# A change to a kernel

A Trainium2 kernel in raw Bass. Each change is traced through the code before it is run; then its result is given, and at the end why.

## The inputs

From the reference program:

~~~python
D_MODEL = 1024
BATCH = 1
SEQ = 256
DEPTH = 1
MIX_WIDTH = D_MODEL
HYENA_WIDTH = MIX_WIDTH // 2
HYENA_ORDER = 2
HYENA_GROUPS = 8
SHORT_CONV_WIDTH = 3
FILTER_EMB_DIM = 33
FILTER_BANDS = (FILTER_EMB_DIM - 1) // 2
FILTER_HIDDEN = 64
DECAY_TARGET = 1e-2
FAST_DECAY_PCT = 0.3
SLOW_DECAY_PCT = 1.5
ATTN_WIDTH = MIX_WIDTH - HYENA_WIDTH
ATTN_HEADS = 4
ATTN_HEAD_DIM = ATTN_WIDTH // (2 * ATTN_HEADS)
Q_BLOCK = 128
HYENA_COLS = (HYENA_ORDER + 1) * HYENA_WIDTH
IN_COLS = HYENA_COLS + 3 * ATTN_WIDTH
N_EXPERTS = 16
EC_CAPACITY_FACTOR = 2
EXPERT_FF = 2816
NORM_EPS = 1e-6
DEPTH_2 = 2
D_FF = 2816
PLE_DIM = 256
CONV_WIDTH = 3
CONV_CH = 512
S5_CH = 512
S5_GROUP = 16
S5_GROUPS = S5_CH // S5_GROUP
S5_STATE = 64
AB_IN = 3 * CONV_CH + S5_CH
N_HEADS = 8
HEAD_DIM = 128
N_KV_HEADS = 2
IDX_HEADS = 8
IDX_DIM = 64
TOPK_MAX = 256
C_SIZES = (N_HEADS * HEAD_DIM, N_KV_HEADS * HEAD_DIM, N_KV_HEADS * HEAD_DIM,
           IDX_HEADS * IDX_DIM, IDX_DIM, IDX_HEADS)
def setup_inputs(seed=0):
    out = dict(first_inputs(seed))
    for name, value in second_inputs(seed + 1).items():
        if name != "x":
            out[name + "_2"] = value
    return out
def setup_inputs(seed=0):
    import zlib
    import numpy as np
    out = dict(_drawn_inputs(seed))
    spreads = {}
    factors = {'filt_freq': 2.883,
     'hyena_norm_g': 3.883,
     'lambda_k1': 3.225,
     'lambda_k2': 2.883,
     'subln_g': 4.519,
     'ffn_norm_g': 4.702,
     'final_norm_g': 8.278,
     's5_lam_re_2': 64.0,
     's5_lam_im_2': 64.0,
     's5_log_dt_2': 64.0,
     's5_b_re_2': 64.0,
     's5_b_im_2': 64.0,
     's5_c_re_2': 64.0,
     's5_c_im_2': 64.0,
     's5_b_glu_2': 64.0,
     's5_w_glu_2': 2.764}
    for name, (base, spread) in spreads.items():
        noise = np.random.default_rng([zlib.crc32(name.encode()), seed]).standard_normal(out[name].shape)
        drawn = base * np.exp(spread * noise) if base else spread * noise
        out[name] = jnp.asarray(drawn.astype(out[name].dtype))
    for name, factor in factors.items():
        out[name] = (out[name] * factor).astype(out[name].dtype)
    return out
~~~

## The kernel

This version passes the check below. Parts that the changes do not touch are left out, as marked.

~~~python
import math
from contextlib import ExitStack
import numpy as np
import concourse.bass as bass
from concourse import mybir
F32 = mybir.dt.float32
F32R = mybir.dt.float32r
I32 = mybir.dt.int32
ALU = mybir.AluOpType
ACT = mybir.ActivationFunctionType
AX = mybir.AxisListType.X
P = 128
S = 256
ST = S // P
D = 1024
DK = D // P
EPS = 1e-6
HY = 512
HC = HY // P
# ... lines 20 to 23 left out
HEADS, DH = 4, 64
# ... lines 25 to 39 left out
S5G, S5C, S5N = 32, 16, 64
# ... lines 41 to 44 left out
SLOT = 3072
SLOTS = 8
WIDE = 12
FIRST_WIDE = DK + 3
WIDE_USES = 3 * DK * NE
# ... lines 50 to 55 stand in the diff
FIX = {}
_at = 0
for _n, _w in [("ident", P), ("ones", P), ("ones0", P), ("group_mean", P), ("mask_b", 2), ("mask_c", 2), ("seed1", P), ("seed2", P), ("slot_no", CAP),
# ... lines 59 to 66 left out
R0 = HT0 + DK * S
# ... lines 68 to 73 left out
HIGHS = 6
class InOrder:
# ... lines 76 to 78 left out
        self.engine = engine
        return self
    def __call__(self, instruction):
        self.count += 1
        instruction.then_inc(self.done, 1)
        self.engine.wait_ge(self.done, self.count)
class Ring:
    def __init__(self):
        self.marks = [0] * WIDE
        self.last = [-1] * WIDE
        self.mark = {}
        self.freed = {}
    @staticmethod
    def slot_of(n):
        if FIRST_WIDE <= n < FIRST_WIDE + WIDE_USES:
            return (n - FIRST_WIDE + FIRST_WIDE % SLOTS) % WIDE
        if FIRST_NARROW <= n < FIRST_NARROW + NARROW_USES:
            return (n - FIRST_NARROW) % NARROW
        return n % SLOTS
# ... lines 98 to 100 left out
        self.mark[n] = self.marks[s]
        self.freed[n] = self.last[s] + 1
        self.last[s] = n
# ... lines 104 to 110 left out
class Stage:
    def __init__(self, tensor, scalar, vector, gpsimd=None):
        self.tensor, self.scalar, self.vector = tensor, scalar, vector
        self.gpsimd = gpsimd or (lambda pool: None)
# ... lines 115 to 122 left out
def meet(k, name, engine, i):
    engine.drain().then_inc(k.passed[name], 1)
    for other in ENGINES:
        if other != name:
            engine.wait_ge(k.passed[other], i + 1)
def setup(nc, stack):
    k = Core()
    k.nc = nc
    base = -(-nc.sbuf_base // 32) * 32
    place = lambda name, at, shape, dt: nc.alloc_sbuf_tensor_at(name, shape, dt, offset=base + 4 * at)
    at_arena, at_work = SLOTS * SLOT, SLOTS * SLOT + ARENA
    k.ring = place("ring", 0, [P, SLOTS * SLOT], F32)
    k.arena = place("arena", at_arena, [P, ARENA], F32)
    k.work = place("work", at_work, [P, WORK], F32)
# ... lines 137 to 141 left out
    k.w_low = place("w_low", 0, [P, SLOTS * SLOT // D, DK, P], F32R)
    k.w_high = place("w_high", at_work + 6144, [P, HIGHS, DK, P], F32R)
    k.hT_low = place("hT_low", at_arena + HT0, [P, DK, S], F32R)
    k.hT_high = place("hT_high", at_arena + R0 + 7168, [P, DK, S], F32R)
    k.gate_high = [place(f"gate_high{i}", at_work + 4096 * i, [P, DK // 2, D], F32R) for i in range(2)]
# ... lines 147 to 152 stand in the diff
    k.begin = {}
    k.h_splits = k.w_splits = k.w_highs = 0
    made = {}
    def sem(name):
        if name not in made:
            made[name] = stack.enter_context(nc.semaphore(name))
        return made[name]
    k.sem = sem
    k.vector_order, k.pool_order = InOrder(sem("vector_order")), InOrder(sem("pool_order"))
    k.slot_ready = [k.sem(f"slot_ready{i}") for i in range(WIDE)]
    k.ready = lambda n: k.slot_ready[Ring.slot_of(n)]
    k.slot_freed = k.sem("slot_freed")
    k.use = Ring()
    k.passed = {name: k.sem(f"{name}_passed") for name in ENGINES}
    k.x = k.arena[:, X0:X0 + ST * D].rearrange("p (t d) -> p t d", t=ST)
    k.hT = k.arena[:, HT0:HT0 + DK * S].rearrange("p (k s) -> p k s", k=DK)
# ... lines 169 to 171 left out
def fix(k, name):
    a, w = FIX[name]
    return k.arena[:, a:a + w]
def slot(k, n, width=SLOT):
    s = Ring.slot_of(n)
    if s >= SLOTS:
        return k.work[:, (s - SLOTS) * SLOT:(s - SLOTS) * SLOT + width]
    return k.ring[:, s * SLOT:s * SLOT + width]
def area(core, at, width, /, **shape):
    return view(core.arena[:, R0 + at:R0 + at + width], **shape)
def work(core, at, width, /, **shape):
    return view(core.work[:, at:at + width], **shape)
def view(v, /, **shape):
    if not shape:
        return v
    names = list(shape)
    return v.rearrange(f"p ({' '.join(names)} z) -> p {' '.join(names)} z", **shape)
# ... lines 189 to 201 left out
    step(vector.scalar_tensor_tensor(out=out, in0=n, scalar=-c1, in1=angle, op0=ALU.mult, op1=ALU.add))
    step(vector.scalar_tensor_tensor(out=out, in0=n, scalar=-c2, in1=out, op0=ALU.mult, op1=ALU.add))
    step(vector.scalar_tensor_tensor(out=out, in0=n, scalar=-c3, in1=out, op0=ALU.mult, op1=ALU.add))
# ... lines 205 to 220 left out
    b.taps = area(k, 0, 4096, t=ST, n=4)
    b.mag = area(k, 4096, 1024, b=2)
# ... lines 223 to 231 left out
    b.prods = area(k, 7168, 2048, n=4), work(k, 9216, 2048, n=4)
# ... lines 233 to 256 left out
POOL_SPLITS = (2, 4, 6)
DVE_SPLITS = tuple(c for c in range(W_IN_TILES) if c not in POOL_SPLITS)
def prologue(k, t, first_out):
    sem = k.sem
# ... lines 261 to 267 left out
    column_done, convolved, copied, centre_put = sem("column_done"), sem("convolved"), sem("copied"), sem("centre_put")
    win_high, win_split, hT_high, hT_split = (sem(f"ffn_{s}") for s in ("w13_high", "w13_split", "h_high", "h_split"))
# ... lines 270 to 277 left out
    mix_put, skip_put, pool_split = sem("mix_put"), sem("skip_put"), sem("pool_split")
    sq_put, ms_done, at_root, at_inverse = sem("sq_put"), sem("ms_done"), sem("at_root"), sem("at_inverse")
    k.h_splits, k.w_splits, k.w_highs = DK, len(DVE_SPLITS), W_IN_TILES
# ... lines 281 to 288 left out
    v_parts = (k.w_high[:, 20 % HIGHS:], k.w_low[:, 20:])
# ... lines 290 to 297 left out
    def raw(c):
        return slot(k, c // 3)[:, (c % 3) * D:(c % 3 + 1) * D].rearrange("p (k f) -> p k f", k=DK)
# ... lines 300 to 424 left out
        def outputs(h):
            pe.wait_ge(aT_put, h + 1)
            for kc in range(ST):
                last = pe.matmul(k.ps[:, 7, 0:S], b.v[:, kc, h * P:(h + 1) * P], b.aT[:, h % 2, kc, :],
                                 start=(kc == 0), stop=(kc == ST - 1))
            last.then_inc(o_done, 1)
        pe.wait_ge(fixed_loaded, 16)
        pe.wait_ge(normed, 2)
        for bank in range(4):
# ... lines 434 to 526 left out
        def put(c):
            act.wait_ge(column_done, c + 1)
            if c < 12:
                act.activation(b.u[:, c, :], k.ps[:, c % 3, 0:S], ACT.Identity, scale=conv_w[:, 12 + c:13 + c],
                               bias=conv_b[:, c:c + 1]).then_inc(centre_put, 1)
            else:
                act.wait_ge(freq_ready, FREQS)
                act.activation(b.qk[:, c - 12, :], k.ps[:, c % 3, 0:S], ACT.Copy).then_inc(copied, 1)
# ... lines 535 to 584 left out
        for i, kk in enumerate(KK_ORDER):
# ... lines 586 to 640 left out
        step = k.vector_order.on(dve)
        def low(c):
            if c in POOL_SPLITS:
                return
            dve.wait_ge(win_high, c + 1)
            dve.tensor_tensor(k.w_low[:, c], raw(c), k.w_high[:, c % HIGHS].bitcast(F32), ALU.subtract).then_inc(win_split, 1)
# ... lines 647 to 683 left out
        def gate(o, c):
            if c == 0:
                dve.wait_ge(gated, HC * o)
            dve.wait_ge(wave_done, HC * o + c + 1)
            dve.wait_ge(skip_put, HC * o + c + 1)
            step(dve.scalar_tensor_tensor(out=z[:, c, :], in0=wave_bank(c), scalar=b.inv[:, 4 * o + c:4 * o + c + 1],
                                          in1=b.zsk[:, c, :], op0=ALU.mult, op1=ALU.add))
            dve.tensor_tensor(z[:, c, :], z[:, c, :], b.u[:, 4 * o + c, :], ALU.mult).then_inc(gated, 1)
# ... lines 692 to 728 left out
        for i, kk in enumerate(KK_ORDER):
# ... lines 730 to 822 left out
        for kk in chunks:
# ... lines 824 to 845 left out
    sem = k.sem
# ... lines 847 to 852 left out
    router_loaded, h_high, h_split = sem("router_loaded"), sem("ffn_h_high"), sem("ffn_h_split")
    h_before = k.h_splits
    k.h_splits = h_before + ST
# ... lines 856 to 868 left out
    slot_of = area(k, 7136, 32, t=ST)
# ... lines 870 to 936 left out
        def scaled(t):
            act.activation(h[:, t, :], k.x[:, t, :], ACT.Copy, scale=m[:, 4 + t:5 + t]).then_inc(r_ready, 1)
            act.activation(h_parts[0][:, t, :], k.x[:, t, :], ACT.Copy, scale=m[:, 4 + t:5 + t]).then_inc(h_high, 1)
# ... lines 940 to 950 left out
        for kk in range(DK):
# ... lines 952 to 955 left out
        step = k.vector_order.on(dve)
# ... lines 957 to 1006 left out
    def gpsimd(pool):
        for t in range(ST):
            pool.wait_ge(r_ready, 2 + t)
            pool.wait_ge(h_high, h_before + t + 1)
            pool.tensor_tensor(h_parts[1][:, t, :], h[:, t, :], h_parts[0][:, t, :].bitcast(F32), ALU.subtract).then_inc(h_split, 1)
# ... lines 1012 to 1014 left out
    sem = k.sem
# ... lines 1016 to 1024 left out
    per = 3 * DK
    mark = [k.use.landing(base + n) for n in range(per)]
# ... lines 1027 to 1055 left out
    def gpsimd(pool):
        with pool.Fori(1, NE) as e:
            pool.wait_ge(gate_up_done, e + 1)
            pool.tensor_copy(xe, k.xin[:, :, bass.ds(e * CAP, CAP)]).then_inc(x_ready, 1)
# ... lines 1060 to 1117 left out
    def scalar(act):
        act.wait_ge(sem("weight_ready"), 2)
        act.dma_start(k.final_g, final_norm_g.partition_broadcast(P)).then_inc(sem("g_loaded"), 16)
        rates.scalar(act)
        with act.Fori(0, NE) as e:
            act.wait_ge(gate_up_done, e + 2)
            for half in range(2):
                act.activation(silu[:, half * FH:(half + 1) * FH], k.ps[:, half, 0:FH], ACT.Silu).then_inc(silu_put, 1)
            act.wait_ge(turned, e + 1)
            act.activation(hidT[:, 0:4, :], k.ps[:, 4, :], ACT.Copy).then_inc(hidT_put, 1)
# ... lines 1128 to 1151 left out
        step = k.vector_order.on(dve)
        for n, bank in enumerate(EARLY_BANKS):
# ... lines 1154 to 1160 left out
    for _ in range(count):
# ... lines 1162 to 1164 left out
        last = pe.matmul(k.ps[:, bank, :], k.weightT[:, q, t * P:(t + 1) * P], k.Y[:, q, half * 512:(half + 1) * 512],
                         start=(q == parts[0]), stop=(q == parts[-1]))
# ... lines 1167 to 1169 left out
        self.k, self.x_put, self.bank = k, k.sem("x_put"), k.sem("x_turned")
# ... lines 1171 to 1183 left out
    def scalar(self, act):
        self.copy(act, lambda out, src: act.activation(out, src, ACT.Copy), (1, 3))
# ... lines 1186 to 1188 left out
    sem = k.sem
# ... lines 1190 to 1202 left out
    def scalar(act):
        act.wait_ge(sem("down_done"), NE)
        k.begin[0].scalar(act)
        act.wait_ge(ms_ready, 3)
        act.activation(m[:, 2:4], m[:, 2:4], ACT.Sqrt).then_inc(root, 1)
        turn.scalar(act)
    def vector(dve):
        step = k.vector_order.on(dve)
# ... lines 1211 to 1224 left out
    def gpsimd(pool):
        k.begin[0].gpsimd(pool)
    return Stage(tensor, scalar, vector, gpsimd)
class NormAndTurn:
    def __init__(self, k, sums_done, sums_before, factor, bank=4, ahead=0, seed=None, behind=None):
        sem = k.sem
        self.bank, self.ahead = bank, ahead
        self.spare = (7, 0) if bank == 4 else (7, 7)
        self.k, self.sums_done, self.sums_before, self.factor = k, sums_done, sums_before, factor
# ... lines 1234 to 1243 left out
    def of(self, t, a, w=1):
# ... lines 1245 to 1283 left out
        write = lambda out, src, g, b: act.activation(out, src, ACT.Identity, scale=g, bias=b)
        last = self.copy(act, write, [(0, 0), (0, 1)])
# ... lines 1286 to 1290 left out
        step = k.vector_order.on(dve)
# ... lines 1292 to 1313 left out
def residual(k, pe, seed, tiles=range(ST)):
    for t in tiles:
        for kk in range(DK):
# ... lines 1317 to 1325 left out
def ffn(k, u, base, slots=SLOTS, beside=None, project=None):
    sem = k.sem
    (h_high, h_split, w13_high, w2_high, w13_split, w2_split, pair_done, silu_put, hidden_put,
     hidden_high, hidden_split, sums_done) = (
        sem(f"ffn_{s}") for s in ("h_high", "h_split", "w13_high", "w2_high", "w13_split", "w2_split", "pair_done", "silu_put", "hidden_put", "hidden_high", "hidden_split",
                                  "sums_done"))
# ... lines 1332 to 1334 left out
    sums = area(k, 4 * S, 2 * S, n=2)
    rest_put, sum_put = sem("ffn_rest_put"), sem("ffn_sum_put")
    bank = lambda c, w: 4 + 2 * (c % 2) + w
    assert R0 + 3072 <= ARENA - PARTS
    before = FC * u
    h_before, w_before, high_before = k.h_splits, k.w_splits, k.w_highs
    k.h_splits, k.w_splits, k.w_highs = h_before + DK, w_before + 2 * FC, high_before + 2 * FC
# ... lines 1342 to 1345 left out
    def raw(c, w):
        return slot(k, base + c)[:, w * D:(w + 1) * D].rearrange("p (k f) -> p k f", k=DK)
    def tensor(pe):
# ... lines 1349 to 1361 left out
        def down(c, e=0):
# ... lines 1363 to 1365 left out
            def part(t, half, i, j):
# ... lines 1367 to 1398 left out
    def pair_low(engine, c, w, e=0):
        engine.wait_ge(w13_high, e * (2 * UNROLL) + (high_before + 2 * c + w + 1))
        engine.tensor_tensor(k.w13[:, c % 2, w, 1], raw(c, w), k.w13[:, c % 2, w, 0].bitcast(F32),
                             ALU.subtract).then_inc(w13_split, 1)
    def first_highs(act):
        for w in range(2):
            pair_high(act, 0, w)
    def first_lows(pool):
        for w in range(2):
            pair_low(pool, 0, w)
    k.begin[u] = Stage(None, first_highs, None, first_lows)
    def scalar(act):
        def down_high(c, e=0):
            if c:
                act.wait_ge(k.slot_freed, e * UNROLL + (base + c - 1))
            act.activation(k.w2[:, c % 2, 0], slot(k, base + c)[:, 2 * D:3 * D], ACT.Copy).then_inc(w2_high, 1)
        def chunk(c, e=0):
            for w in range(2):
                act.wait_ge(pair_done, e * (2 * UNROLL) + (2 * (before + c) + w + 1))
                act.activation(sums[:, w, :], k.ps[:, bank(c, w), S:2 * S], ACT.Copy).then_inc(rest_put, 1)
# ... lines 1419 to 1423 left out
            act.activation(k.hidsplit[:, c % 2, 0], hidden[:, c % 2, :], ACT.Copy).then_inc(hidden_high, 1)
# ... lines 1425 to 1430 left out
        for kk in range(DK):
            act.activation(k.hsplit[:, 0, kk, :], k.hT[:, kk, :], ACT.Copy).then_inc(h_high, 1)
# ... lines 1433 to 1435 left out
        with act.Fori(0, TURNS) as e:
            for c in range(UNROLL):
# ... lines 1438 to 1443 stand in the diff
            dve.wait_ge(w2_high, e * UNROLL + (before + c + 1))
            dve.tensor_tensor(k.w2[:, c % 2, 1], slot(k, base + c)[:, 2 * D:3 * D], k.w2[:, c % 2, 0].bitcast(F32),
                              ALU.subtract).then_inc(w2_split, 1)
        def chunk(c, e=0):
            for w in range(2):
                dve.wait_ge(rest_put, e * (2 * UNROLL) + (2 * (before + c) + w + 1))
                dve.tensor_tensor(sums[:, w, :], sums[:, w, :], k.ps[:, bank(c, w), 0:S], ALU.add).then_inc(sum_put, 1)
# ... lines 1451 to 1456 left out
            dve.tensor_tensor(k.hidsplit[:, c % 2, 1], hidden[:, c % 2, :], k.hidsplit[:, c % 2, 0].bitcast(F32),
                              ALU.subtract).then_inc(hidden_split, 1)
# ... lines 1459 to 1462 left out
        for kk in range(DK):
            dve.wait_ge(h_high, h_before + kk + 1)
            dve.tensor_tensor(k.hsplit[:, 1, kk, :], k.hT[:, kk, :], k.hsplit[:, 0, kk, :].bitcast(F32),
                              ALU.subtract).then_inc(h_split, 1)
# ... lines 1467 to 1473 left out
            chunk(c)
        norm.vector(dve)
# ... lines 1476 to 1481 stand in the diff
    return Stage(tensor, scalar, vector, gpsimd)
def s5_small(k):
    small = fix(k, "small").rearrange("p (n i) -> p n i", n=16)
    return lambda i: small[:, i, :]
class Rates:
    def __init__(self, k):
        self.k, self.sm = k, s5_small(k)
# ... lines 1489 to 1491 left out
    def scalar(self, act):
        sm = self.sm
        act.wait_ge(self.loaded, 16)
        act.activation(self.dt, self.dt, ACT.Exp).then_inc(self.exp1, 1)
        act.wait_ge(self.exp_arg, 1)
        act.activation(sm(2), sm(2), ACT.Exp).then_inc(self.mag_put, 1)
        act.wait_ge(self.sin_arg, 3)
        act.activation(sm(4), sm(4), ACT.Sin).then_inc(self.sin_done, 1)
        act.activation(sm(5), sm(5), ACT.Sin).then_inc(self.sin_done, 1)
    def vector(self, dve):
        step, sm = self.k.vector_order.on(dve), self.sm
# ... lines 1503 to 1506 left out
        dve.tensor_tensor(sm(2), lr, dt, ALU.mult).then_inc(self.exp_arg, 1)
        step(dve.tensor_tensor(sm(3), li, dt, ALU.mult))
        step(range_reduce(step, dve, sm(4), sm(3), sm(5)))
        step(dve.scalar_tensor_tensor(out=sm(5), in0=sm(4), scalar=-1.0, in1=sm(4), op0=ALU.mult, op1=ALU.max))
        dve.tensor_scalar(sm(5), sm(5), -1.0, math.pi / 2, ALU.mult, ALU.add).then_inc(self.sin_arg, 1)
# ... lines 1512 to 1522 left out
        step(dve.tensor_tensor(sm(9), sm(9), sm(10), ALU.add))
        step(dve.tensor_tensor(sm(9), sm(9), sm(6), ALU.mult))
        step(dve.tensor_tensor(sm(10), sm(8), lr, ALU.mult))
# ... lines 1526 to 1555 stand in the diff
                hh = slice(h, h + rows)
                a1, a2 = (a[:, 0:rows * n].rearrange("p (i t) -> p i t", t=n) for a in (m1, m2))
                step(pool.tensor_tensor(a1, cosT[:, hh, 0:n], pr[:, hh], ALU.mult))
                step(pool.tensor_tensor(a2, sinT[:, hh, 0:n], pi[:, hh], ALU.mult))
                step(pool.tensor_tensor(cosT[:, hh, n:2 * n], a1, a2, ALU.subtract))
                step(pool.tensor_tensor(a1, cosT[:, hh, 0:n], pi[:, hh], ALU.mult))
# ... lines 1562 to 1595 stand in the diff
    names = ("bc_turned", "bc_put", "input_done", "v_parts", "v_put", "w_put", "s_put", "s_put_dve", "y_done",
             "gelu_arg", "z_put", "glu_done", "sig_put", "ya_put", "yb_put")
    q = {s: sem(f"s5_{s}") for s in names}
    B = {"column_done": 22, "copied": 10}
# ... lines 1600 to 1620 stand in the diff
        return k.ps[:, 4 + c, 0:S]
    def turn_blocks(pe):
        pe.wait_ge(q["bc_put"], 1)
        for n in range(4):
            for j in range(4):
# ... lines 1626 to 1685 stand in the diff
        pe.wait_ge(q["ya_put"], 2)
        for kk in range(2):
# ... lines 1688 to 1699 left out
        for kk in range(2, 4):
# ... lines 1701 to 1709 left out
        pe.drain().then_inc(k.slot_freed, 3)
        norm.tensor(pe)
# ... lines 1712 to 1725 stand in the diff
        for c in range(4):
            act.wait_ge(q["glu_done"], c + 1)
            act.activation(u[:, c, :], glu_bank(c), ACT.Sigmoid, bias=fix(k, "b_glu")[:, c:c + 1]).then_inc(q["sig_put"], 1)
        act.wait_ge(q["ya_put"], 4)
        act.wait_ge(q["y_done"], 8)
        k.begin[1].scalar(act)
        norm.scalar(act)
    def vector(dve):
        step = k.vector_order.on(dve)
        def gate(j):
            dve.wait_ge(q["copied"], B["copied"] + 4 + 3 * j + 3)
            h, gc, gb, y = gates[:, j, 0, :], gates[:, j, 1, :], gates[:, j, 2, :], mixT[:, j, :]
            step(dve.tensor_tensor(h, h, gc, ALU.mult))
            step(dve.tensor_scalar(y, h, conv_w[:, 8 + j:9 + j], None, ALU.mult))
            step(dve.scalar_tensor_tensor(out=y[:, 1:S], in0=h[:, 0:S - 1], scalar=conv_w[:, 4 + j:5 + j], in1=y[:, 1:S],
                                          op0=ALU.mult, op1=ALU.add))
            step(dve.scalar_tensor_tensor(out=y[:, 2:S], in0=h[:, 0:S - 2], scalar=conv_w[:, j:j + 1], in1=y[:, 2:S],
                                          op0=ALU.mult, op1=ALU.add))
            dve.tensor_tensor(y, y, gb, ALU.mult).then_inc(q["ya_put"], 1)
# ... lines 1745 to 1781 stand in the diff
            dve.wait_ge(q["sig_put"], c + 1)
            dve.tensor_tensor(mixT[:, 4 + c, :], z[:, c, :], u[:, c, :], ALU.mult).then_inc(q["yb_put"], 1)
# ... lines 1784 to 1802 stand in the diff
    n_proj = base + 3
    p_sb = slot(k, n_proj)[:, 2 * D:2 * D + 2 * S].rearrange("p (k s) -> p k s", k=2)
    proj_done = k.sem("ple_proj_done")
    def project(pe, t):
        if t == 0:
            pe.wait_ge(k.ready(n_proj), k.use.mark[n_proj])
# ... lines 1809 to 1815 left out
def ple(k, u, base, project, out=None):
    sem = k.sem
    proj_done, gate_done, sig_put, part_put, turned, x_put, stored = (
        sem(f"ple_{s}") for s in ("proj_done", "gate_done", "sig_put", "part_put", "turned", "x_put", "stored"))
    before = 2 * ST * u
    h_high, h_split, w_high, w_split = (sem(f"ffn_{s}") for s in ("h_high", "h_split", "w13_high", "w13_split"))
    h_before, w_before, high_before = k.h_splits, k.w_splits, k.w_highs
    k.h_splits, k.w_splits, k.w_highs = h_before + DK, w_before + DK, high_before + DK
    low = k.w_low.rearrange("p c k f -> p c (k f)")
    w_parts = lambda kk: (k.gate_high[kk // 4][:, kk % 4], low[:, 3 * Ring.slot_of(base + kk // 3) + kk % 3])
    raw = lambda kk: slot(k, base + kk // 3)[:, (kk % 3) * D:(kk % 3 + 1) * D]
    sig = area(k, 1024, 2048, n=4)
    def tensor(pe):
        project(pe, 1)
        for kk in range(DK):
            pe.wait_ge(h_split, h_before + kk + 1)
            pe.wait_ge(w_split, w_before + kk + 1)
# ... lines 1833 to 1857 left out
        for kk in range(DK):
# ... lines 1859 to 1875 left out
        for kk in range(DK):
# ... lines 1877 to 1895 left out
    def gpsimd(pool):
        if out is None:
            pool.wait_ge(w_split, w_before + DK)
            k.begin[2].gpsimd(pool)
    return Stage(tensor, scalar, vector, gpsimd)
def sparse_attention(k, base, causal, positions):
    sem = k.sem
# ... lines 1903 to 1905 left out
    B = {"column_done": 38, "copied": 26, "sin_arg": 3, "sin_done": 4, "score_done": 2 * HEADS, "score_read": 2 * HEADS, "score_put": HEADS, "exp_done": 4 * HEADS, "p_put": ST * HEADS,
# ... lines 1907 to 1943 left out
    h_high, h_split, w_high, w_split = (sem(f"ffn_{s}") for s in ("h_high", "h_split", "w13_high", "w13_split"))
    POOL_LOWS = {(0, 0): 1, (0, 1): 2, (4, 0): 4, (4, 1): 5, (5, 0): 7}
    h_before, w_before, high_before = k.h_splits, k.w_splits, k.w_highs
    k.h_splits, k.w_splits, k.w_highs = h_before + DK, w_before + 2 * C_SLOTS - len(POOL_LOWS), high_before + 2 * (C_SLOTS - 1)
    low = k.w_low.rearrange("p c k f -> p (c k f)")
# ... lines 1949 to 1952 left out
        at = Ring.slot_of(base + n) * SLOT
# ... lines 1954 to 1961 left out
        part = pr[:, :, c0:c0 + heads * width].rearrange("p t (h d) -> p t h d", d=width)
        t1, t2 = part[:, :, :, 0:half], part[:, :, :, half:2 * half]
# ... lines 1964 to 1977 left out
        def columns(n, between=lambda kk: None):
# ... lines 1979 to 2005 left out
        def index(i):
            t, h = i // IH, i % IH
            if i == 0:
                pe.wait_ge(q["turned_put"], INDEX_TURNS)
            if i >= 4:
                pe.wait_ge(q["relu_put"], i - 3)
            r = ID * (h % 2)
            pe.matmul(k.ps[:, 4 + i % 4, 0:P * (t + 1)], qiT[r:r + ID, h // 2, t * P:(t + 1) * P], kiT[r:r + ID, 0:P * (t + 1)],
                      start=True, stop=True).then_inc(q["index_done"], 1)
# ... lines 2015 to 2043 left out
        def outputs(h):
            pe.wait_ge(q["pT_put"], B["pT_put"] + h + 1)
            if h >= 2:
                pe.wait_ge(q["o_put"], B["o_put"] + h - 1)
            kv = h // (QH // KVH)
            for kc in range(ST):
                last = pe.matmul(k.ps[:, 4 + h % 2, 0:S], v[:, kc, kv * HD:(kv + 1) * HD], pT[:, h % 2, kc, :],
                                 start=(kc == 0), stop=(kc == ST - 1))
            last.then_inc(q["o_done"], 1)
# ... lines 2053 to 2121 left out
        for kk in range(DK):
# ... lines 2123 to 2168 left out
        step = k.vector_order.on(dve)
        def lows(n, half):
            split_low(dve, n, half).then_inc(w_split, 1)
        for kk in range(DK):
# ... lines 2173 to 2182 left out
        step(dve.scalar_tensor_tensor(out=arg[:, 1], in0=arg[:, 0], scalar=-1.0, in1=arg[:, 0], op0=ALU.mult, op1=ALU.max))
# ... lines 2184 to 2243 left out
        step = k.pool_order.on(pool)
# ... lines 2245 to 2263 left out
        step = k.pool_order.on(pool)
# ... lines 2265 to 2273 left out
    def add(new, stage):
        nonlocal loads
        loads += new
        stages.append(stage)
# ... lines 2278 to 2308 left out
def laid_out_second(a):
    def by_state(v):
        v = np.asarray(v)
# ... lines 2312 to 2318 stand in the diff
    glu = np.asarray(a["s5_w_glu_2"][0]).reshape(4, P, CC).transpose(1, 0, 2).reshape(P, 4 * CC)
    s5_slots = [np.concatenate(columns[3 * i:3 * i + 3], 1) for i in range(5)] + [np.concatenate([columns[15], glu], 1)]
# ... lines 2321 to 2352 left out
def program(nc, t, out):
    with ExitStack() as stack:
# ... lines 2355 to 2366 left out
        with nc.Block() as block:
            @block.sync
            def _(sync):
# ... lines 2370 to 2374 left out
            def _(pe):
# ... lines 2376 to 2379 left out
            def _(act):
# ... lines 2381 to 2384 left out
            def _(dve):
# ... lines 2386 to 2389 left out
            def _(pool):
# ... lines 2391 to 2393 left out
def constants():
# ... lines 2395 to 2418 left out
    return {
# ... lines 2420 to 2425 left out
        "mask_c": np.tile(np.kron(np.eye(2, dtype=f32), np.ones((S5C, 1), f32)), (4, 1)),
# ... lines 2427 to 2430 left out
def laid_out(a):
# ... lines 2432 to 2439 left out
    parts.update(attn_g=by_channel(a["attn_norm_g"]), conv_w=by_channel(a["conv_w"]), conv_b=by_channel(a["conv_b"]),
                 skip=by_channel(a["hyena_skip"]), hy_g=by_channel(a["hyena_norm_g"]), subln_g=by_channel(a["subln_g"]),
                 ffn_g=by_channel(a["ffn_norm_g"]), filt=filt, conv_w2=by_channel(a["conv_w_2"]),
                 s5_d=by_channel(a["s5_d_2"]), b_glu=by_channel(a["s5_b_glu_2"]),
# ... lines 2444 to 2452 left out
    tiles = [down[:, g, m * P:(m + 1) * P] if m < FT else np.concatenate([down[:, g, FT * P:], down[:, g + 1, FT * P:]], 1)
             for g, m in DOWN_TILES]
# ... lines 2455 to 2472 left out
~~~

## The check

Each version is built for the chip and then run in the instruction-level simulator with its race detector on. The run must end, and the outputs must be finite and agree with the reference within bounds. A version can fail by a data race, a semaphore race, a deadlock, NaN or inf, wrong values, a read of memory that it has not written, or a refusal by the build. The simulator fills memory that was never written with NaN and refuses most reads of bytes that still belong to an earlier tile.

## Change 1, to the kernel above

~~~diff
--- before.py
+++ after.py
@@ -50,6 +50,7 @@
 FIRST_NARROW = FIRST_WIDE + WIDE_USES
 NARROW = 5
 S5_SLOTS = 6
+S2 = S // 2
 ARENA = 16256
 NARROW_USES = FF // P + S5_SLOTS + 3
 WORK = 12288
@@ -147,6 +148,8 @@
     k.c_high = [place(f"c_high{i}", at_work + at, [P, SLOT], F32R) for i, at in enumerate((0, 5632))]
     k.c_hT_high = place("c_hT_high", at_work + 10240, [P, DK, S], F32R)
     k.c_hT_low = place("c_hT_low", at_arena + R0 + C_HT_LOW, [P, DK, S], F32R)
+    k.s5_split = place("s5_split", at_work + 5120, [P, 3, D], F32R)
+    k.s5_high = place("s5_high", at_arena + R0 + 3072, [P, 2, D], F32R)
     k.ps = stack.enter_context(nc.psum_tensor("ps", [P, 8, 512], F32))
     k.norms = 0
     k.hT_puts = 4
@@ -1438,6 +1441,8 @@
                 chunk(c, e)
         for c in range(TURNS * UNROLL, FC):
             chunk(c)
+        if u == 0:
+            k.begin["state"].scalar(act)
         norm.scalar(act)
     def vector(dve):
         def down_low(c, e=0):
@@ -1476,6 +1481,7 @@
     def gpsimd(pool):
         if u == 0:
             beside.gpsimd(pool)
+            k.begin["state"].gpsimd(pool)
         if u == 2:
             pool.wait_ge(pair_done, 2 * (before + FC - 2) + 2)
             k.begin["columns"](pool)
@@ -1526,30 +1532,43 @@
         step(dve.tensor_tensor(sm(11), sm(7), li, ALU.mult))
         step(dve.tensor_tensor(sm(10), sm(10), sm(11), ALU.subtract))
         step(dve.tensor_tensor(sm(10), sm(10), sm(6), ALU.mult))
+def s5_upper(k, at, width, /, **shape):
+    return view(k.ring[:, NARROW * SLOT + at:NARROW * SLOT + at + width], **shape)
 def s5_phases(k):
-    at = NARROW * SLOT
-    return [view(k.ring[:, at + 4096 * n:at + 4096 * (n + 1)], i=16) for n in range(2)]
+    return [s5_upper(k, 2048 * n, 2048, i=16) for n in range(2)]
 def s5_blocks(k):
-    return area(k, 3072, 2048, n=4)
+    return area(k, 3072, 2048, n=4), s5_upper(k, 6144, 2048, n=4)
 class Phases:
     def __init__(self, k, s5_params):
         self.k, self.s5_params = k, s5_params
         self.loaded = k.sem("s5_params_loaded")
-        self.par = area(k, 2048, 1024)
+        self.par = s5_upper(k, 5120, 1024)
     def scalar(self, act):
         act.dma_start(self.par, self.s5_params).then_inc(self.loaded, 16)
     def gpsimd(self, pool):
         k = self.k
         step, sm = k.pool_order.on(pool), s5_small(k)
         cosT, sinT = s5_phases(k)
-        scratch = NARROW * SLOT + 8192
-        m1, m2 = k.ring[:, scratch:scratch + 512], k.ring[:, scratch + 512:scratch + 1024]
+        m1, m2 = s5_upper(k, 4096, 512), s5_upper(k, 4608, 512)
+        def double(c, sn):
+            step(pool.tensor_tensor(sm(14), c, c, ALU.mult))
+            step(pool.tensor_tensor(sm(15), sn, sn, ALU.mult))
+            step(pool.tensor_tensor(sm(13), c, sn, ALU.mult))
+            step(pool.tensor_tensor(sm(13), sm(13), sm(13), ALU.add))
+            step(pool.tensor_tensor(sm(12), sm(14), sm(15), ALU.subtract))
+        def product(out, x, y, op):
+            step(pool.tensor_tensor(sm(14), x[0], y[0], ALU.mult))
+            step(pool.tensor_tensor(sm(15), x[1], y[1], ALU.mult))
+            step(pool.tensor_tensor(out, sm(14), sm(15), op))
         step(pool.memset(cosT[:, :, 0:1], 1.0))
         step(pool.memset(sinT[:, :, 0:1], 0.0))
-        step(pool.tensor_copy(sm(12), sm(5)))
-        step(pool.tensor_copy(sm(13), sm(4)))
+        step(pool.tensor_tensor(sm(6), sm(2), sm(2), ALU.mult))
+        step(pool.tensor_tensor(sm(3), sm(2), sm(5), ALU.mult))
+        product(sm(0), (sm(3), sm(8)), (sm(9), sm(10)), ALU.subtract)
+        product(sm(1), (sm(3), sm(8)), (sm(10), sm(9)), ALU.add)
+        double(sm(5), sm(4))
         n = 1
-        while n < S:
+        while n < S2:
             pr, pi = (sm(i).unsqueeze(2).to_broadcast([P, 16, n]) for i in (12, 13))
             rows = min(16, 512 // n)
             for h in range(0, 16, rows):
@@ -1562,34 +1581,33 @@
                 step(pool.tensor_tensor(a2, sinT[:, hh, 0:n], pr[:, hh], ALU.mult))
                 step(pool.tensor_tensor(sinT[:, hh, n:2 * n], a1, a2, ALU.add))
             n *= 2
-            if n < S:
-                step(pool.tensor_tensor(sm(14), sm(12), sm(12), ALU.mult))
-                step(pool.tensor_tensor(sm(15), sm(13), sm(13), ALU.mult))
-                step(pool.tensor_tensor(sm(13), sm(12), sm(13), ALU.mult))
-                step(pool.tensor_tensor(sm(13), sm(13), sm(13), ALU.add))
-                step(pool.tensor_tensor(sm(12), sm(14), sm(15), ALU.subtract))
-        b_in = self.par[:, 0:512].rearrange("p (n i c) -> p n i c", n=2, i=16)
-        c_in = self.par[:, 512:1024].rearrange("p (n q s) -> p n q s", n=2, q=4)
-        blocks = s5_blocks(k)
-        fre, fim = (sm(i).unsqueeze(2).to_broadcast([P, 16, S5C]) for i in (9, 10))
+            if n < S2:
+                double(sm(12), sm(13))
+        b_in, c_in = (self.par[:, at:at + 512].rearrange("p (n i c) -> p n i c", n=2, i=16) for at in (0, 512))
+        b_blocks, c_blocks = s5_blocks(k)
         t1, t2 = (a[:, 0:256].rearrange("p (i c) -> p i c", i=16) for a in (m1, m2))
-        mb, mc = fix(k, "mask_b"), fix(k, "mask_c")
+        mb = fix(k, "mask_b")
+        def put(out, part, sign=1.0):
+            out = out.rearrange("p (i g c) -> p i g c", i=16, g=2)
+            for g in range(2):
+                last = pool.tensor_scalar(out[:, :, g, :], part, mb[:, g:g + 1], sign, ALU.mult, ALU.mult)
+                if g == 0:
+                    step(last)
+            return last
+        def scaled(part, re, im, n):
+            re, im = (sm(i).unsqueeze(2).to_broadcast([P, 16, S5C]) for i in (re, im))
+            step(pool.tensor_tensor(t1, part[:, n], re, ALU.mult))
+            step(pool.tensor_tensor(t2, part[:, 1 - n], im, ALU.mult))
+            step(pool.tensor_tensor(t1, t1, t2, ALU.add if n else ALU.subtract))
+            return t1
         pool.wait_ge(self.loaded, 16)
-        for n, op in enumerate((ALU.subtract, ALU.add)):
-            step(pool.tensor_tensor(t1, b_in[:, n], fre, ALU.mult))
-            step(pool.tensor_tensor(t2, b_in[:, 1 - n], fim, ALU.mult))
-            step(pool.tensor_tensor(t1, t1, t2, op))
-            out = blocks[:, n].rearrange("p (i g c) -> p i g c", i=16, g=2)
-            for g in range(2):
-                step(pool.tensor_scalar(out[:, :, g, :], t1, mb[:, g:g + 1], None, ALU.mult))
+        for v, factor in enumerate(((9, 10), (0, 1))):
+            for n in range(2):
+                step(put(b_blocks[:, 2 * v + n], scaled(b_in, *factor, n)))
         for n in range(2):
-            out = blocks[:, 2 + n].rearrange("p (q g s) -> p q g s", q=4, g=2)
-            for g in range(2):
-                last = pool.tensor_scalar(out[:, :, g, :], c_in[:, n], mc[:, g:g + 1], -1.0 if n else 1.0, ALU.mult, ALU.mult)
-                if n and g:
-                    last.then_inc(k.sem("s5_bc_put"), 1)
-                else:
-                    step(last)
+            step(put(c_blocks[:, n], c_in[:, n], -1.0 if n else 1.0))
+        step(put(c_blocks[:, 2], scaled(c_in, 3, 8, 0)))
+        put(c_blocks[:, 3], scaled(c_in, 3, 8, 1), -1.0).then_inc(k.sem("s5_bc_put"), 1)
 def conv_s5(k, base):
     sem = k.sem
     n_out = base + S5_SLOTS
@@ -1600,21 +1618,57 @@
     q.update({s: sem(s) for s in B})
     mixT = area(k, 0, 2048, c=DK)
     u = area(k, 2048, 1024, q=4)
-    blocks = s5_blocks(k)
-    bT = area(k, 5120, 1024, n=2, q=4)
-    cT = area(k, 6144, 1024, n=2, q=4)
+    blocks, cT = s5_blocks(k)
+    bT = area(k, 5120, 2048, n=4, q=4)
+    tap = s5_upper(k, 8192, 128, q=4)
     z = area(k, 7168, 1024, q=4)
     gates = work(k, 0, 3072, j=4, n=3)
     cosT, sinT = s5_phases(k)
-    mag = s5_small(k)(2)
-    prods = [work(k, 8192, 2048, n=4, i=2), work(k, 10240, 2048, n=4, i=2), area(k, 8704, 2048, n=4, i=2), work(k, 3072, 2048, n=4, i=2)]
+    mag = s5_small(k)(6)
+    prods = [work(k, 8192, 2048, n=4, i=4), work(k, 10240, 2048, n=4, i=4), area(k, 8704, 2048, n=4, i=4), work(k, 3072, 2048, n=4, i=4)]
+    flat_low = k.w_low.rearrange("p c k f -> p (c k f)")
+    h_at = NARROW * SLOT + 4096
+    hT_high = flat_low[:, h_at:h_at + DK * S].rearrange("p (k s) -> p k s", k=DK)
+    hT_low = k.s5_split[:, 0:2].rearrange("p a (k s) -> p (a k) s", s=S)
+    h_high, h_split, w_high, w_split = (sem(f"ffn_{s}") for s in ("h_high", "h_split", "w13_high", "w13_split"))
+    pool_split = sem("pool_split")
+    h_before, w_before, high_before, pool_before = k.h_splits, k.w_splits, k.w_highs, len(POOL_SPLITS)
+    POOL_LOWS = (0, 1, 3, 5, 7, 9, 11, 13, 15)
+    DVE_LOWS = tuple(i for i in range(16) if i not in POOL_LOWS)
+    k.h_splits, k.w_splits, k.w_highs = h_before + DK, w_before + len(DVE_LOWS), high_before + 16
     conv_w = fix(k, "conv_w2")
     out_done = sem("out_done")
     norm = NormAndTurn(k, out_done, 2 * ST, 1.0, seed=fix(k, "seed2"))
     def phases(j):
-        return cosT[:, 2 * j:2 * j + 2, :], sinT[:, 2 * j:2 * j + 2, :]
+        return cosT[:, 4 * j:4 * j + 4, :], sinT[:, 4 * j:4 * j + 4, :]
+    def raw(i):
+        return slot(k, base + i // 3)[:, (i % 3) * D:(i % 3 + 1) * D]
+    def column_high(i):
+        if i == 1:
+            return k.gate_high[0][:, 3]
+        if i == 0 or (i > 3 and i % 3 == 1):
+            return k.s5_split[:, 2]
+        return k.s5_high[:, 1 if i % 3 == 2 else 0]
+    def column_low(i):
+        at = Ring.slot_of(base + i // 3) * SLOT + (i % 3) * D
+        return flat_low[:, at:at + D]
+    def put_high(act, i):
+        act.wait_ge(k.ready(base + i // 3), k.use.mark[base + i // 3])
+        act.activation(column_high(i), raw(i), ACT.Copy).then_inc(w_high, 1)
+    def put_low(engine, i):
+        engine.wait_ge(w_high, high_before + i + 1)
+        return engine.tensor_tensor(column_low(i), raw(i), column_high(i).bitcast(F32), ALU.subtract)
+    def first_highs(act):
+        put_high(act, 0)
+        put_high(act, 1)
+    def first_lows(pool):
+        for i in POOL_LOWS[:2]:
+            put_low(pool, i).then_inc(pool_split, 1)
+    k.begin["state"] = Stage(None, first_highs, None, first_lows)
     def column_bank(i):
         return k.ps[:, 6 + i % 2, 0:S]
+    def by_parity(v):
+        return v.rearrange("p (two t) -> p two t", two=2)
     def y_bank(q, rows=slice(0, P)):
         return k.ps[rows, 4 + q // 2, (q % 2) * S:(q % 2 + 1) * S]
     def glu_bank(c):
@@ -1626,60 +1680,86 @@
                 last = pe.transpose(k.ps[:, n, j * P:(j + 1) * P], blocks[:, n, j * P:(j + 1) * P], k.ident)
             last.then_inc(q["bc_turned"], 1)
     k.begin["blocks"] = turn_blocks
+    def taps(pe):
+        pe.wait_ge(h_high, h_before + 1)
+        for j in range(4):
+            for n in range(2):
+                last = pe.matmul(k.ps[:, 5, j * P:(j + 1) * P], blocks[:, n, j * P:(j + 1) * P], cT[:, n, j * P:(j + 1) * P],
+                                 start=(n == 0), stop=(n == 1))
+        last.then_inc(q["bc_turned"], 1)
     def tensor(pe):
         def column(i, rows=range(DK)):
-            n = base + i // 3
-            if i % 3 == 0 or i == 15:
-                pe.wait_ge(k.ready(n), k.use.mark[n])
+            if i in POOL_LOWS:
+                pe.wait_ge(pool_split, pool_before + POOL_LOWS.index(i) + 1)
+            else:
+                pe.wait_ge(w_split, w_before + DVE_LOWS.index(i) + 1)
             if i >= 2:
                 pe.wait_ge(q["copied"], B["copied"] + i - 1)
-            w = slot(k, n)[:, (i % 3) * D:(i % 3 + 1) * D].rearrange("p (k f) -> p k f", k=DK)
+            high, low = (w.rearrange("p (k f) -> p k f", k=DK) for w in (column_high(i), column_low(i)))
             for kk in rows:
-                last = pe.matmul(column_bank(i), w[:, kk, :], k.hT[:, kk, :], start=(kk == 0), stop=(kk == DK - 1))
+                if i == 0:
+                    pe.wait_ge(h_split, h_before + kk + 1)
+                pe.matmul(column_bank(i), high[:, kk, :], hT_high[:, kk, :], start=(kk == 0), stop=False)
+                pe.matmul(column_bank(i), low[:, kk, :], hT_high[:, kk, :], start=False, stop=False)
+                last = pe.matmul(column_bank(i), high[:, kk, :], hT_low[:, kk, :], start=False, stop=(kk == DK - 1))
             if kk < DK - 1:
                 return
             last.then_inc(q["column_done"], 1)
             if i % 3 == 2:
                 pe.drain().then_inc(k.slot_freed, 1)
         def states(j):
-            pe.wait_ge(q["copied"], B["copied"] + j // 2 + 1)
-            for i in range(2):
-                tile = 2 * j + i
-                r = 32 * (tile % 4)
-                for n in range(2):
-                    last = pe.matmul(k.ps[:, 2 * (j % 2) + i, n * S:(n + 1) * S], bT[r:r + 32, n, tile // 4, :],
-                                     u[r:r + 32, tile // 4, :], start=True, stop=True)
+            pe.wait_ge(q["copied"], B["copied"] + j + 1)
+            if j:
+                pe.wait_ge(q["v_parts"], 4 * j)
+            for n in range(2):
+                for odd in range(2):
+                    for i in range(4):
+                        r = 32 * i
+                        last = pe.matmul(k.ps[:, i, n * S2 + odd:(n + 1) * S2], bT[r:r + 32, 2 * odd + n, j, :],
+                                         u[r:r + 32, j, odd * S2:(odd + 1) * S2 - odd], start=not odd, stop=bool(odd))
             last.then_inc(q["input_done"], 1)
         def outputs(j):
-            pe.wait_ge(q["s_put_dve"], 2 * (j + 2))
-            pe.wait_ge(q["s_put"], 2 * (j + 2))
-            for at, (n, part) in enumerate(((0, 1), (0, 3), (1, 0), (1, 2))):
-                for i in range(4):
-                    r = 32 * i
-                    last = pe.matmul(y_bank(j // 2, slice(r, r + 32)), cT[:, n, j // 2, r:r + 32],
-                                     prods[(j + i // 2) % 4][:, part, i % 2, :], start=(at == 0), stop=(at == 3))
+            pe.wait_ge(q["s_put_dve"], 2 * (j + 1))
+            pe.wait_ge(q["s_put"], 2 * (j + 1))
+            for odd in range(2):
+                if odd:
+                    for i in range(4):
+                        r = 32 * i
+                        pe.matmul(y_bank(j, slice(r, r + 32))[:, S2:], tap[r:r + 32, j, :], u[r:r + 32, j, S2:],
+                                  start=True, stop=False)
+                for at, (n, part) in enumerate(((0, 1), (0, 3), (1, 0), (1, 2))):
+                    for i in range(4):
+                        r = 32 * i
+                        last = pe.matmul(y_bank(j, slice(r, r + 32))[:, odd * S2:(odd + 1) * S2],
+                                         cT[:, 2 * odd + n, j * P + r:j * P + r + 32], prods[j][:, part, i, :],
+                                         start=(at == 0 and not odd), stop=(at == 3))
             last.then_inc(q["y_done"], 2)
         def out_part(t, half, kk):
             w = slot(k, n_out + kk // 3)[:, (kk % 3) * D + half * 512:(kk % 3) * D + (half + 1) * 512]
             return pe.matmul(k.ps[:, 2 * t + half, :], mixT[:, kk, t * P:(t + 1) * P], w, start=False,
                              stop=(kk == DK - 1), skip_group_check=True)
+        taps(pe)
         column(0)
         column(1, range(DK // 2))
         pe.wait_ge(q["bc_put"], 5)
         states(0)
+        column(1, range(DK // 2, DK))
+        column(2)
         states(1)
-        column(1, range(DK // 2, DK))
-        at = 2
-        for j in range(8):
-            if j < 6:
-                pe.wait_ge(q["v_parts"], 4 * (j + 1))
-                states(j + 2)
-            for _ in range(1 if j in (5, 7) else 2):
-                column(at)
-                at += 1
-            if j % 2:
-                outputs(j - 1)
-        pe.wait_ge(q["v_parts"], 4 * 8)
+        column(3)
+        column(4)
+        states(2)
+        column(5)
+        states(3)
+        column(6)
+        pe.wait_ge(q["bc_put"], 6)
+        for j in range(4):
+            for i in range(7 + 2 * j, 9 + 2 * j):
+                if i < 15:
+                    column(i)
+            outputs(j)
+        column(15)
+        pe.wait_ge(q["v_parts"], 4 * 4)
         residual(k, pe, fix(k, "seed1"))
         for n in range(n_out, n_out + 3):
             pe.wait_ge(k.ready(n), k.use.mark[n])
@@ -1712,14 +1792,27 @@
     def scalar(act):
         def copied(i):
             act.wait_ge(q["column_done"], B["column_done"] + i + 1)
-            out = u[:, i, :] if i < 4 else gates[:, (i - 4) // 3, (i - 4) % 3, :]
-            act.activation(out, column_bank(i), ACT.Copy).then_inc(q["copied"], 1)
+            if i < 4:
+                out, bank = by_parity(u[:, i, :]), column_bank(i).rearrange("p (t two) -> p two t", two=2)
+            else:
+                out, bank = gates[:, (i - 4) // 3, (i - 4) % 3, :], column_bank(i)
+            act.activation(out, bank, ACT.Copy).then_inc(q["copied"], 1)
+        act.wait_ge(q["bc_put"], 1)
+        for kk in range(DK):
+            act.activation(hT_high[:, kk, :], k.hT[:, kk, :], ACT.Copy).then_inc(h_high, 1)
         for n in range(4):
             act.wait_ge(q["bc_turned"], n + 1)
-            act.activation((bT if n < 2 else cT)[:, n % 2], k.ps[:, n, :].rearrange("p (q c) -> p q c", q=4),
-                           ACT.Copy).then_inc(q["bc_put"], 1)
+            act.activation(bT[:, n], k.ps[:, n, :].rearrange("p (q c) -> p q c", q=4), ACT.Copy).then_inc(q["bc_put"], 1)
+        put_high(act, 2)
+        act.wait_ge(q["bc_turned"], 5)
+        for i in range(4):
+            r = 32 * i
+            last = act.activation(tap[r:r + 32], k.ps[r:r + 32, 5, :].rearrange("p (q c) -> p q c", q=4)[:, :, r:r + 32], ACT.Copy)
+        last.then_inc(q["bc_put"], 1)
         for i in range(16):
             copied(i)
+            if i + 3 < 16:
+                put_high(act, i + 3)
         for c in range(4):
             act.wait_ge(q["gelu_arg"], c + 1)
             act.activation(z[:, c, :], z[:, c, :], ACT.Gelu_apprx_tanh).then_inc(q["z_put"], 1)
@@ -1745,37 +1838,49 @@
         def turn_back(j):
             c, sn = phases(j)
             dve.wait_ge(q["input_done"], j + 1)
-            if j >= 4:
-                dve.wait_ge(q["y_done"], 2 * (j // 2) - 2)
-            bre, bim = (k.ps[:, 2 * (j % 2):2 * (j % 2) + 2, n * S:(n + 1) * S] for n in range(2))
+            bre, bim = (k.ps[:, 0:4, n * S2:(n + 1) * S2] for n in range(2))
             for n, (x, y) in enumerate(((bre, c), (bim, sn), (bim, c), (bre, sn))):
-                dve.tensor_tensor(prods[j % 4][:, n], x, y, ALU.mult).then_inc(q["v_parts"], 1)
+                dve.tensor_tensor(prods[j][:, n], x, y, ALU.mult).then_inc(q["v_parts"], 1)
         def scan(j):
             c, sn = phases(j)
-            part = prods[j % 4]
+            part = prods[j]
             for n in range(2):
                 dve.wait_ge(q["v_put"], 2 * j + n + 1)
-                for i in range(2):
-                    tile = 2 * j + i
-                    dve.tensor_tensor_scan(part[:, 2 * n, i, :], mag[:, tile:tile + 1].to_broadcast([P, S]),
+                for i in range(4):
+                    tile = 4 * j + i
+                    dve.tensor_tensor_scan(part[:, 2 * n, i, :], mag[:, tile:tile + 1].to_broadcast([P, S2]),
                                            part[:, 2 * n, i, :], 0.0, ALU.mult, ALU.add).then_inc(q["w_put"], 1)
-            dve.wait_ge(q["w_put"], 4 * j + 4)
+            dve.wait_ge(q["w_put"], 8 * j + 8)
             dve.tensor_tensor(part[:, 1], part[:, 0], c, ALU.mult).then_inc(q["s_put_dve"], 1)
             dve.scalar_tensor_tensor(out=part[:, 3], in0=part[:, 2], scalar=-1.0, in1=sn, op0=ALU.mult,
                                      op1=ALU.mult).then_inc(q["s_put_dve"], 1)
+        def low(i):
+            put_low(dve, i).then_inc(w_split, 1)
+        for kk in range(DK):
+            dve.wait_ge(h_high, h_before + kk + 1)
+            dve.tensor_tensor(hT_low[:, kk, :], k.hT[:, kk, :], hT_high[:, kk, :].bitcast(F32), ALU.subtract).then_inc(h_split, 1)
+        low(2)
         turn_back(0)
-        for j in range(8):
-            if j < 7:
-                turn_back(j + 1)
-            scan(j)
-            if j == 4:
-                gate(0)
-            if j == 6:
-                gate(1)
+        low(4)
+        turn_back(1)
+        scan(0)
+        low(6)
+        turn_back(2)
+        scan(1)
+        low(8)
+        gate(0)
+        turn_back(3)
+        scan(2)
+        low(10)
+        gate(1)
+        scan(3)
+        low(12)
+        low(14)
         for c in range(4):
             dve.wait_ge(q["y_done"], 4 * (c // 2 + 1))
-            dve.scalar_tensor_tensor(out=z[:, c, :], in0=u[:, c, :], scalar=fix(k, "s5_d")[:, c:c + 1],
-                                     in1=y_bank(c), op0=ALU.mult, op1=ALU.add).then_inc(q["gelu_arg"], 1)
+            dve.scalar_tensor_tensor(out=z[:, c, :].rearrange("p (t two) -> p two t", two=2), in0=by_parity(u[:, c, :]),
+                                     scalar=fix(k, "s5_d")[:, c:c + 1], in1=by_parity(y_bank(c)),
+                                     op0=ALU.mult, op1=ALU.add).then_inc(q["gelu_arg"], 1)
         gate(2)
         gate(3)
         for c in range(4):
@@ -1784,19 +1889,32 @@
         norm.vector(dve)
     def gpsimd(pool):
         def add(j):
-            part = prods[j % 4]
+            part = prods[j]
             pool.wait_ge(q["v_parts"], 4 * j + 4)
             pool.tensor_tensor(part[:, 0], part[:, 0], part[:, 1], ALU.add).then_inc(q["v_put"], 1)
             pool.tensor_tensor(part[:, 2], part[:, 2], part[:, 3], ALU.subtract).then_inc(q["v_put"], 1)
-        add(0)
-        for j in range(8):
-            if j < 7:
-                add(j + 1)
+        def turn_on(j):
             c, sn = phases(j)
-            part = prods[j % 4]
             for n, phase in enumerate((sn, c)):
                 pool.wait_ge(q["s_put_dve"], 2 * j + n + 1)
-                pool.tensor_tensor(part[:, 2 * n], part[:, 2 * n], phase, ALU.mult).then_inc(q["s_put"], 1)
+                pool.tensor_tensor(prods[j][:, 2 * n], prods[j][:, 2 * n], phase, ALU.mult).then_inc(q["s_put"], 1)
+        def low(i):
+            put_low(pool, i).then_inc(pool_split, 1)
+        low(3)
+        add(0)
+        low(5)
+        add(1)
+        turn_on(0)
+        low(7)
+        add(2)
+        turn_on(1)
+        low(9)
+        add(3)
+        low(11)
+        turn_on(2)
+        low(13)
+        turn_on(3)
+        low(15)
         k.begin[1].gpsimd(pool)
     return Stage(tensor, scalar, vector, gpsimd)
 def projection(k, base):
@@ -2312,7 +2430,7 @@
         v = v.reshape(S5G // 2, 2 * S5N, -1)
         return v.transpose(1, 0, 2).reshape(P, -1)
     log_dt = np.repeat(np.asarray(a["s5_log_dt_2"][0])[:, None], S5N, 1)
-    c_parts = [np.asarray(a[n][0]).reshape(4, P, S5N).transpose(1, 0, 2).reshape(P, -1) for n in ("s5_c_re_2", "s5_c_im_2")]
+    c_parts = [by_state(np.asarray(a[n][0]).transpose(0, 2, 1)) for n in ("s5_c_re_2", "s5_c_im_2")]
     rates = [by_state(a["s5_lam_re_2"][0]), by_state(a["s5_lam_im_2"][0]), by_state(log_dt)]
     params = [by_state(a["s5_b_re_2"][0]), by_state(a["s5_b_im_2"][0])] + c_parts
     columns = np.asarray(a["ab_w_in_2"][0]).reshape(DK, P, 16, P)[:, :, S5_ORDER].transpose(2, 1, 0, 3).reshape(16, P, D)
~~~

### Trace

1. Hunks, in order.
- `S2 = 128` is added.
- New F32R places: `s5_split` at work 5120..8192, `s5_high` at area 3072..5120.
- ffn 0 gets `begin["state"]` on act (after the last `chunk`) and on pool (after `beside`).
- Phases: half-length cosT/sinT, and new m1, m2, par and c blocks in the upper ring. The pool arithmetic now builds A·f, A², C·A, with sm(0), sm(1), sm(3), sm(6) rewritten.
- conv_s5: split hT and split columns (`ffn_*` and `pool_split` semaphores), taps in bank 5, four state rounds instead of eight, parity-ordered u.
- Act, DVE and pool queues are reordered.
- Host: `c_parts` become state-major.

2. Upper ring, floats from NARROW*SLOT = 15360, with 9216 available: cosT 0..2048, sinT 2048..4096, m1 4096..4608, m2 4608..5120, par 5120..6144, cT 6144..8192, tap 8192..8320. `h_at` puts hT_high at 4096..6144, over m1, m2 and par. Can act overwrite them early? `act.wait_ge(q["bc_put"], 1)` precedes the hT_high loop. The first bc_put is pool's last `put(c_blocks[:, 3], ...)`, and every earlier pool instruction was waited for by `step`. The overlay is ordered.

3. Could later weight loads hit hT_high or cT? The load waits are left out. In the old order column 14 freed its slot before the outputs that needed the last phase products, so a safe load wait already had to lie later than that. The final `slot_freed, 3` follows everything here.

4. Work area: gates 0..3072, column_high(1) = `gate_high[0][:, 3]` 3072..4096, prods[3] 3072..5120, hT_low 5120..7168, `s5_split[:, 2]` 7168..8192, prods[0] and prods[1] 8192..12288. prods[3] is written in turn_back(3) after input_done 4; states(3) follows column(1) on PE, whose matmuls complete in order. first_highs write 7168 and 3072 while ffn 0 may still run: act's chunk(21) has waited `pair_done` for both halves, so the pair matmuls on w13 are finished. The w13 placement is left out.

5. Does s5_high (area 3072..5120) destroy the b blocks? Blocks 0,1 are 3072..4096 and blocks 2,3 are 4096..5120. put_high(2) writes `s5_high[:, 1]` = 4096..5120 after bc_turned 4, when all four transposes are done. taps reads only n = 0,1. put_high(3) writes 3072..4096 after `act.wait_ge(q["bc_turned"], 5)`, which taps increments.

6. High buffers rotate: `s5_split[2]` holds 0,4,7,10,13; `s5_high[1]` 2,5,8,11,14; `s5_high[0]` 3,6,9,12,15. put_high(i+3) follows copied(i), hence column_done i+1. Column 4 (i=1) replaces 0; 5 (i=2) replaces 2; 15 (i=12) replaces 12. All are finished.

7. Semaphore counts. w_high runs 0..15 in act order, 16 added. DVE_LOWS is the even numbers 2..14, seven increments in DVE order. POOL_LOWS is nine, from base 3, in pool order 0,1,3,...,15. h_split gets 8. Could begin[1]'s pool increments of w13_split satisfy PE's last wait? They need act's begin[1] highs, after `y_done, 8`; outputs(3) follows column(14), so DVE's seventh increment came first. Whether any unseen user of pool_split relies on an old total is left out.

8. Deadlock by hand.
- Start: PE taps needs h_high; act supplies it after bc_put 1. column(0) needs pool_split 4 from ffn 0. states(0) needs bc_put 5 and copied 11; act does the four bT copies, put_high(2), tap (after bc_turned 5), then copied(0).
- Middle: column(2) needs DVE low(2), which stands before turn_back(0). column(4) needs low(4), before turn_back(1). states(2) needs v_parts 8. states(3) needs v_parts 12, so turn_back(2), behind scan(0) (pool add(0)) and low(6) (put_high after copied(3)). column(7) needs pool low(7), behind turn_on(0). column(8) needs DVE low(8), behind scan(1), whose add(1) stands before turn_on(0).
- Late: column(10) needs gate(0) (columns to 6), turn_back(3), scan(2) (add(2), before low(9)). column(12) needs gate(1) (columns to 9), scan(3) (add(3)). Last: outputs(3) needs turn_on(3), after low(13); column(15) needs pool low(15) and slot base+5, which reuses slot base+0, freed at column(2).
No cycle.

9. In-place lows: `column_low` has the same bytes as `raw`, read and written element for element; act's read is closed by the w_high wait. Column 15's low covers only the first D of its slot; the glu part stays.

10. PSUM. states puts row tile i alone in bank i, so row tiles never share a bank. n=0 writes columns 0..128, then 127 columns from 1 with `start=False`; the n=1 start then clears bits only after n=0 is complete. Banks are rewritten after `v_parts, 4 * j`. In outputs, tap starts columns 128.. in quadrant r after the even group stopped; at=0 with odd adds to it. Tap i uses row tile and quadrant r, so quadrants differ. DVE reads bank 4 after y_done 4 and bank 5 after 8, past both users. The Trainium skill does not say how column 0, which the stop matmul does not cover, is judged; on the chip `last_mm` has no effect.

11. Arithmetic. s_2m = A²s_2m-2 + A·B·u_2m-1 + B·u_2m: v=0 uses sm(9),sm(10), v=1 uses sm(0),sm(1) = A·f, with odd inputs shifted by one column. Scan factor sm(6) = mag², phase 2θ from `double(sm(5), sm(4))`; n runs 1..64. Odd outputs use Re(CA), -Im(CA) in cT 2,3, plus tap = Re(CB). taps sums B_re·C_re + B_im·(-C_im), with diagonal 32-blocks copied as input rows by output columns. cT slice j*P+r is tile 4j+i. sm(8) is computed in left-out lines; its use with lr and li fits mag·sin.

12. Parity. u is written `two t` from a bank read `t two`; z is written back by `(t two)`. Consistent. Host C becomes [128,16,16], 256 floats per part, as `c_in` reads it.

13. Act now reads all of k.hT, parts of which DVE may have put, with no hT wait printed in this stage. The old PE columns also had none, and `meet` makes each engine wait for all others; its call sites are left out. No printed line makes this a race.

14. Forecast: no fault was followed to a failure. The riskiest new access is act's put_high(3) over blocks 0,1, closed by the bc_turned 5 wait. What remains open is hidden: the hT ordering, other users of pool_split and the group check.

Verdict before the run: it passes the check (chance of passing: 77 in 100).

### Result

The version passed the check. It also gave the right result on a Trainium2 chip.

## Why change 1 passed

A near version failed with a data race:

~~~text
PsumBankConflict: PSUM bank conflict (core 0): PE WRITE(ps) and the earlier PE WRITE(ps) both use PSUM bank 0, partitions 0-31, and nothing orders them: the earlier instruction is PE instruction #5533 and engine PE is only synchronized with PE instructions through #5520. PSUM collision: two Tensor Engine matmuls from different row tiles (stationary operands at SBUF partitions 0 and 32, tiling mode 32x128) write the same PSUM bank quadrant (partitions 0-127 and 0-127) without ordering. The PE array runs different row tiles of one tiling mode concurrently; on trn2 this is NRT error 1004 (PSUM_COLLISION) at 4 or more fp32 columns per matmul and silently wrong sums at 1-2 columns.
[cut]
~~~

From that version to this one:

~~~diff
--- before.py
+++ after.py
@@ -1710,13 +1710,12 @@
         def states(j):
             pe.wait_ge(q["copied"], B["copied"] + j + 1)
-            if j >= 2:
-                pe.wait_ge(q["v_parts"], 4 * (j - 1))
-            for odd in range(2):
-                for i in range(4):
-                    r = 32 * i
-                    for n in range(2):
-                        out = k.ps[:, 2 * (j % 2) + n, i * S2:(i + 1) * S2]
-                        last = pe.matmul(out[:, odd:], bT[r:r + 32, 2 * odd + n, j, :], u[r:r + 32, j, odd * S2:(odd + 1) * S2 - odd],
-                                         start=(i == 0 and not odd), stop=bool(odd), skip_group_check=True)
+            if j:
+                pe.wait_ge(q["v_parts"], 4 * j)
+            for n in range(2):
+                for odd in range(2):
+                    for i in range(4):
+                        r = 32 * i
+                        last = pe.matmul(k.ps[:, i, n * S2 + odd:(n + 1) * S2], bT[r:r + 32, 2 * odd + n, j, :],
+                                         u[r:r + 32, j, odd * S2:(odd + 1) * S2 - odd], start=not odd, stop=bool(odd))
             last.then_inc(q["input_done"], 1)
         def outputs(j):
@@ -1840,5 +1839,5 @@
             c, sn = phases(j)
             dve.wait_ge(q["input_done"], j + 1)
-            bre, bim = (k.ps[:, 2 * (j % 2) + n, :].rearrange("p (i s) -> p i s", i=4) for n in range(2))
+            bre, bim = (k.ps[:, 0:4, n * S2:(n + 1) * S2] for n in range(2))
             for n, (x, y) in enumerate(((bre, c), (bim, sn), (bim, c), (bre, sn))):
                 dve.tensor_tensor(prods[j][:, n], x, y, ALU.mult).then_inc(q["v_parts"], 1)
@@ -1879,5 +1878,5 @@
         low(14)
         for c in range(4):
-            dve.wait_ge(q["y_done"], 2 * (c + 1))
+            dve.wait_ge(q["y_done"], 4 * (c // 2 + 1))
             dve.scalar_tensor_tensor(out=z[:, c, :].rearrange("p (t two) -> p two t", two=2), in0=by_parity(u[:, c, :]),
                                      scalar=fix(k, "s5_d")[:, c:c + 1], in1=by_parity(y_bank(c)),
~~~

The place most easily broken is `states(j)`. Its stationary operand `bT[r:r + 32, ...]` starts at partition 0, 32, 64 or 96, so its four `i` are four row tiles, each writing all 128 partitions. The rule, stated by the message and by the Trainium skill's PSUM and TensorE tiling text, is that different row tiles of one tiling mode may run at once and must not write one PSUM bank and quadrant unordered.

The near version sent every `i` to `k.ps[:, 2 * (j % 2) + n, i * S2:(i + 1) * S2]`, one bank for four row tiles; disjoint columns do not help. The message names bank 0 with row tiles 0 and 32, which fits `i` = 0 and 1 at `j` = 0, `n` = 0 (likely; it prints ids only).

Here `k.ps[:, i, n * S2 + odd:(n + 1) * S2]` gives row tile `i` its own bank `i`. The two `n` and two `odd` matmuls in a bank share a row tile, so TensorE's program order suffices, and the `start` for `n` = 1 clears bits only after the `n` = 0 group has ended. Now that each round fills banks 0 to 3, `pe.wait_ge(q["v_parts"], 4 * j)` makes PE wait for all of DVE's earlier reads. In `outputs`, tap `i` is row tile `i` but writes only quadrant `i`, so the taps do not meet.

The trace in hindsight. The forecast was right. Step 10 decided it: "row tile i alone in bank i" is the exact property whose absence stopped the near version, and the same step closed the tap quadrants and the DVE reads of banks 4 and 5. Steps 3, 4, 7 and 13 rest partly on left-out lines: the weight loads, the `w13` placement, other users of `pool_split`, and the ordering of `k.hT`. The pass leaves no failure from these in this build. It also settles step 10's doubt: the stop matmul that skips column 0 of each half is accepted without `skip_group_check`. Step 14 ranked the overlay of blocks 0 and 1 as the riskiest access; the near run shows that the bank layout was at least as delicate.

To carry over. When a change regroups matmuls whose stationary operands start at different 32-partition offsets, list the PSUM bank and quadrants that each row tile writes; two row tiles of one tiling mode need different banks or quadrants, or an ordering, and disjoint columns are not enough.
